# A change to a kernel

A Trainium2 kernel in raw Bass. Each change is traced through the code before it is run; then its result is given, and at the end why.

## The inputs

From the reference program:

~~~python
D_MODEL = 1024
BATCH = 1
SEQ = 512
DEPTH = 1
DEC_BATCH = 1
DEC_SEQ = 32
PAST_LEN = 128
CHUNK = 64
N_HEADS = D_MODEL // 128
HEAD_DIM = 64
V_DIM = 2 * HEAD_DIM
QK_WIDTH = N_HEADS * 2 * HEAD_DIM
V_WIDTH = N_HEADS * V_DIM
ROT_DIM = HEAD_DIM // 4
ROPE_THETA = 500000.0
ATTN_SCALE = HEAD_DIM ** -0.5
Q_BLOCK = 128
POOL_WINDOWS = (2, 4, 8, 16)
N_POOL_GROUPS = 4
POOL_WIDTH = D_MODEL // 2
POOL_GROUP_DIM = POOL_WIDTH // N_POOL_GROUPS
POOL_BUF = max(POOL_WINDOWS) - 1
N_EXPERT_GROUPS = 4
EXPERTS_PER_GROUP = 4
N_EXPERTS = N_EXPERT_GROUPS * EXPERTS_PER_GROUP
EXPERT_TOP_K = 2
EXPERT_HIDDEN = D_MODEL // 2
IN_WIDTH = POOL_WIDTH + 2 * QK_WIDTH + V_WIDTH + 2 * D_MODEL
IN_SPLITS = (POOL_WIDTH, POOL_WIDTH + QK_WIDTH, POOL_WIDTH + 2 * QK_WIDTH, POOL_WIDTH + 2 * QK_WIDTH + V_WIDTH)
RMS_EPS = 1e-6
kernel_name = 'hybrid_pool_diffattn_hiermoe_stream_step'
~~~

The reference program's inputs, by name, type and shape:

~~~text
x_prompt: float32 [1, 512, 1024]
x_sample: float32 [1, 32, 1024]
cache_k: float32 [1, 1, 128, 8, 128]
cache_v: float32 [1, 1, 128, 8, 128]
state_pool: float32 [1, 1, 15, 512]
norm_mix_g: float32 [1, 1024]
w_in: float32 [1, 1024, 5632]
b_gate: float32 [1, 2048]
lambda_q1: float32 [1, 64]
lambda_k1: float32 [1, 64]
lambda_q2: float32 [1, 64]
lambda_k2: float32 [1, 64]
subln_g: float32 [1, 128]
pool_w: float32 [1, 4, 128, 128]
pool_scale: float32 [1, 512]
w_pool_branch: float32 [1, 512, 1024]
w_attn_branch: float32 [1, 1024, 1024]
w_out: float32 [1, 1024, 1024]
norm_ffn_g: float32 [1, 1024]
w_router_group: float32 [1, 1024, 4]
b_router_group: float32 [1, 4]
w_router_expert: float32 [1, 4, 1024, 4]
b_router_expert: float32 [1, 4, 4]
w_expert_gate: float32 [1, 16, 1024, 512]
w_expert_up: float32 [1, 16, 1024, 512]
w_expert_down: float32 [1, 16, 512, 1024]
final_norm_g: float32 [1024]
~~~

## The kernel

This version passes the check below. Parts that the changes do not touch are left out, as marked.

~~~python
import math
from contextlib import ExitStack
import concourse.bass as bass
import numpy as np
from concourse import mybir
F32 = mybir.dt.float32
F32R = mybir.dt.float32r
I32 = mybir.dt.int32
ALU = mybir.AluOpType
ACT = mybir.ActivationFunctionType
AX = mybir.AxisListType
P = 128
D = 1024
KD = D // P
SEQ, DEC, PAST = 512, 32, 128
TOK = SEQ + DEC
HALF = TOK // 2
NT = 5
LAST = P - DEC
# ... lines 20 to 26 left out
EXPERTS, EG, EPG, HID = 16, 4, 4, 512
# ... lines 28 to 30 left out
TILES_PER_EXPERT = -(-TOK // P)
ROWS = TILES_PER_EXPERT * EXPERTS
TILE_COLS = TILES_PER_EXPERT + 1
TAIL = 2
NO_ROW = 2048
# ... lines 36 to 38 left out
RA, S, RM = 4, 4, 24
C_ID, C_COS, C_SIN, C_INV, C_TRI, C_ONE = 0, 128, 288, 448, 508, 636
C_IOTA, C_VAL, C_LIST, C_STEP, C_TILE, C_NONE, C_SLOT, C_W = (
    764, 780, 785, 795, 799, 805, 806, 934)
def constants():
    c = np.zeros((P, C_W), np.float32)
    c[:, C_ID:C_ID + P] = np.eye(P)
    pos = np.arange(NT * P).reshape(NT, P)
    pos[4] = np.concatenate([np.arange(SEQ - LAST, SEQ), PAST + np.arange(DEC)])
# ... lines 48 to 69 left out
def build(nc, a, o):
    base0 = nc.sbuf_base
    base0 = (base0 + 63) // 64 * 64
    K = 1024
    ends = [0]
    def at(name, off, shape, dt=F32):
        n = int(np.prod(shape[1:])) * 4
        ends[0] = max(ends[0], off + n)
        return nc.alloc_sbuf_tensor_at(name, shape, dt, offset=base0 + off)
    def region(off):
        pos = [off]
        def take(name, shape, dt=F32):
            t = at(name, pos[0], shape, dt)
            pos[0] += (int(np.prod(shape[1:])) * 4 + 31) // 32 * 32
            return t
        take.pos = pos
        return take
    with ExitStack() as ctx:
        sem = lambda n: ctx.enter_context(nc.semaphore(n))
        wh = at("wh", 0, [P, S, SLOT], F32R)
        wl = at("wl", 16 * K, [P, S, SLOT], F32R)
        x = at("x", 32 * K, [P, NT, D])
        small = region(52 * K)
        cst = small("cst", [P, C_W])
# ... lines 94 to 96 left out
        lamv = at("lamv", 98 * K, [P, 4, HD])
# ... lines 98 to 109 left out
        ratio = small("ratio", [P, 2])
        wgt = small("wgt", [P, NT, 2])
        idi = small("idi", [P, ROWS + 2], I32)
        ydi = small("ydi", [P, ROWS + 2], I32)
        wr = small("wr", [P, KD, EG + EXPERTS])
# ... lines 115 to 122 stand in the diff
        root15 = small("root15", [P, 1])
        HR = 58 * K + 64
        assert small.pos[0] <= HR, small.pos[0]
        hr = region(HR)
        qkv = hr("qkv", [P, NT, 384])
        E = [hr("E0", [P, 2, 384]), hr("E1", [P, 2, 512])]
        qh = hr("qh", [P, TOK], F32R)
        ql = hr("ql", [P, TOK], F32R)
        kh = hr("kh", [P, SEQ], F32R)
        kl = hr("kl", [P, SEQ], F32R)
# ... lines 133 to 138 left out
        assert hr.pos[0] <= 99 * K, hr.pos[0]
        dec = at("dec", 94 * K, [P, 2 * DEC * (KD + 1)], F32R)
# ... lines 141 to 146 left out
        dd = r1("dd", [P, NG, TOK])
        ddh = r1("ddh", [P, NG, TOK], F32R)
        ddl = r1("ddl", [P, NG, TOK], F32R)
        B1 = r1("B1", [P, NG, UW])
        r2 = region(HR)
        mh = r2("mh", [P, KD, TOK], F32R)
        ml = r2("ml", [P, KD, TOK], F32R)
        rsq = at("rsq", r2.pos[0], [P, D])
        gt = r2("gt", [P, 2, TOK])
        assert r2.pos[0] <= 99 * K
        r3 = region(HR)
        xg = r3("xg", [P, 2, D])
        xh = r3("xh", [P, KD, P], F32R)
        xl = r3("xl", [P, KD, P], F32R)
        slot_hot = at("slot_hot", r3.pos[0], [P, 2, NT, P], F32R)
        hid = r3("hid", [P, HID])
# ... lines 163 to 168 stand in the diff
        att = at("att", 99 * K, [P, NT, HEADS, P])
        r4 = region(100 * K + 512)
        plh = r4("plh", [P, NG, TOK], F32R)
        pll = r4("pll", [P, NG, TOK], F32R)
        hTh = at("hTh", 119 * K, [P, KD, TOK], F32R)
        hTl = at("hTl", 136 * K, [P, KD, TOK], F32R)
        mA = at("mA", 153 * K, [P, KD, TOK])
        U = at("U", 153 * K, [P, NG, UW])
        B2 = at("B2", 162 * K, [P, NG - 1, UW])
        gate = at("gate", 170 * K, [P, KD, TOK])
        rawA = at("rawA", 187 * K, [P, RA, SLOT])
        rawM = at("rawM", 99 * K, [P, RM, SLOT])
        r5 = region(195 * K)
# ... lines 182 to 188 left out
        ge = r5("ge", [P, 2, NT, TILE_COLS])
        lv = r5("lv", [P, ROWS])
        lw = r5("lw", [P, ROWS])
        rt = r5("rt", [P, 16, NT])
        assert r5.pos[0] <= 203 * K, r5.pos[0]
        woh = [at(f"woh{i}", o * K, [P, 2, SLOT], F32R) for i, o in enumerate((99, 119))]
        wol = [at(f"wol{i}", o * K, [P, 2, SLOT], F32R) for i, o in enumerate((107, 127))]
        hb = at("hb", 187 * K, [P, 2, D])
        item_hot = at("item_hot", 195 * K, [P, 2, NT, TILE_COLS, EXPERTS], F32R)
        fy = at("fy", 99 * K, [P, NT, D])
        ob = at("ob", 139 * K, [P, NT, D])
        fsq = at("fsq", 159 * K, [P, 2, D])
        sq15 = at("sq15", 167 * K, [P, D])
        gb = at("gb", 203 * K, [P, D])
        rot = at("rot", 203 * K, [P, 4, 160])
        fin = at("fin", 203 * K + 160, [P, NT, HEADS])
        clamped = at("clamped", 96 * K + 256, [P, NT, P])
        ckv = at("ckv", 203 * K + 3584, [P, 2, P])
        stt = at("stt", 116 * K, [16, POOLW])
        pst = at("pst", 203 * K, [P, 2, POOLW])
        assert ends[0] + base0 <= nc.sbuf_usable_end, (ends[0], base0, nc.sbuf_usable_end)
# ... lines 210 to 216 stand in the diff
        hi_done, lo_done, mm_done = sem("hi_done"), sem("lo_done"), sem("mm_done")
        dch, ach = sem("dve_chain"), sem("act_chain")
        ms_done, rt_done, xn_done, xt_mm, xt_hi, xt_lo = (sem(n) for n in (
            "ms_done", "root_done", "xn_done", "xt_mm", "xt_hi", "xt_lo"))
        st_in, st_mm, st_ev, pad_done = sem("state_in"), sem("state_mm"), sem("state_ev"), sem("pad_done")
        last_mm, ws_act, ws_dve, pool_done, dh_done, dl_done = (sem(n) for n in (
            "last_mm", "ws_act", "ws_dve", "pool_done", "pool_hi", "pool_lo"))
        out_done, lam_s, lam_e, lam_done = sem("out_done"), sem("lam_sums"), sem("lam_exp"), sem("lam_done")
        acc_mm, acc_ev, rope_done, vhi_done, vlo_done, ckv_in, kv_out = (sem(n) for n in (
            "acc_mm", "acc_ev", "rope_done", "vhi_done", "vlo_done", "ckv_in", "kv_out"))
        tr_mm, tr_hi, tr_lo, sc_mm, nb_done, exp_done, am_done, ta_mm, ath_done, atl_done, av_mm, av_ev = (
            sem(n) for n in ("tr_mm", "tr_hi", "tr_lo", "sc_mm", "nb_done", "exp_done", "am_done", "ta_mm",
                             "ath_done", "atl_done", "av_mm", "av_ev"))
        sq_done, cl_done, an_done, at_mm, at_hi, at_lo = sem("sq_done"), sem("clamp_done"), sem("an_done"), sem("at_mm"), sem("at_hi"), sem("at_lo")
        ab_sum, ab_hi, ab_lo, o_mm, o_ev = (sem(n) for n in (
            "ab_sum", "ab_hi", "ab_lo", "o_mm", "o_ev"))
        gb_in, h2_done, h2_mm, h2_ev, lg_mm, gd_done, ge_done, sel_done, pos_mm, hot_done, ls_mm, id_done, xg_clear = (
            sem(n) for n in ("gain_in", "h2_done", "h2_mm", "h2_ev", "lg_mm", "gd_done", "ge_done",
                             "sel_done", "pos_mm", "hot_done", "list_mm", "id_done", "xg_clear"))
        eps_done, warm_chain, dec_done = sem("eps_done"), sem("warm_chain"), sem("dec_done")
        cum_done, gb_mm, gb_ev, gate_done = sem("cum_done"), sem("gate_mm"), sem("gate_ev"), sem("gate_done")
        sp_go = sem("sp_go")
        m_raw = [sem(f"m_raw{i}") for i in range(RM)]
        m_hi, m_lo, m_mm, p_go, xg_mm, xg_hi, xg_lo = (sem(n) for n in (
            "m_hi", "m_lo", "m_mm", "pool_go", "xg_mm", "xg_hi", "xg_lo"))
        si_done, hid_done, hid_mm, hid_hi, hid_lo, y_ev = (sem(n) for n in (
            "silu_done", "hid_done", "hid_mm", "hid_hi", "hid_lo", "y_ev"))
        g_in = [sem(f"gather_in{i}") for i in range(2)]
        y_out = [sem(f"y_out{i}") for i in range(2)]
        Y0 = (3 * 16, 2 * 16)
        EXTRA = (ROWS - EXPERTS) // 2
# ... lines 248 to 257 stand in the diff
        def columns(w, c0, rows0, rows=4):
            return w[rows0 * P:(rows0 + rows) * P, c0:c0 + 256].rearrange("(k p) n -> p k n", p=P)
        ws, jobs = [], []
        def job(stage, i, views):
            jobs.append((stage, i, list(range(len(ws), len(ws) + len(views)))))
# ... lines 263 to 284 left out
        HALVES = (slice(0, HD), slice(HD, P))
# ... lines 286 to 318 left out
        def _(sp):
# ... lines 320 to 327 left out
            sp.dma_start(x[0:LAST, 4, :], xp[SEQ - LAST:SEQ]).then_inc(x_in[4], 16)
            sp.dma_start(x[LAST:P, 4, :], xs).then_inc(x_in[4], 16)
            for n in range(4):
                load(n, ws[n])
            sp.dma_start(cst[:, P:C_W], a["cst"][:, P:C_W]).then_inc(cst_in, 16)
            sp.dma_start(stt[0:BUF, :], a["state_pool"][0, 0]).then_inc(st_in, 16)
            sp.dma_start(bg[:], a["b_gate"][0].rearrange("(c p) -> p c", p=P), allow_slow_non_contiguous=True).then_inc(w_small, 16)
            sp.dma_start(psc[:], a["pool_scale"][0].rearrange("(c p) -> p c", p=P), allow_slow_non_contiguous=True).then_inc(w_small, 16)
# ... lines 336 to 350 left out
            def load_head(n, h, q):
                sp.wait_ge(lo_done, n - RA + 1)
                sp.sem_inc(sp_go, 1)
# ... lines 354 to 362 left out
            def head_loads(h):
                g = h - 1
                for q in range(4):
# ... lines 366 to 370 left out
                    if q == 0:
# ... lines 372 to 374 left out
                        sp.sem_inc(sp_go, 1)
                        for k in range(2):
                            sp.dma_start(ckv[:, k, :], a[("cache_k", "cache_v")[k]][0, 0, :, g + 1, :]).then_inc(ckv_in, 16)
            def head_out(g):
                sp.wait_ge(rope_done, g + 1)
                sp.sem_inc(sp_go, 1)
                for j, (dp, ds) in enumerate(((new_k, new_ks), (new_v, new_vs))):
                    c = slice(P * (j + 1), P * (j + 2))
                    sp.dma_start(dp[:, g, :].rearrange("(t p) c -> p t c", p=P), qkv[:, 0:4, c]).then_inc(kv_out, 16)
                    sp.dma_start(ds[:, g, :], qkv[LAST:P, 4, c]).then_inc(kv_out, 16)
# ... lines 385 to 418 left out
            for t in range(4):
                sp.dma_start(acc_rows[t * P:(t + 1) * P], x[:, t, :]).then_inc(acc_in, 16)
            sp.dma_start(acc_rows[SEQ:TOK], x[LAST:P, 4, :]).then_inc(acc_in, 16)
            for par in range(2):
                sp.wait_ge(y_out[par], Y0[par])
# ... lines 424 to 434 stand in the diff
                moe_load(slot, e, c)
            with sp.Fori(0, EXPERTS // 2 - 1) as ip:
                for par in range(2):
                    for c in range(12):
                        next_load(12 * par + c, 2 * ip + 2 + par, c, 24 * ip + 24 + 12 * par + c)
            sp.wait_ge(id_done, 1)
            more = sp.value_load(over[0:1, 0:1], min_val=0, max_val=1)
            with sp.If(more > 0):
                with sp.Fori(0, (ROWS - EXPERTS) // 2) as eh:
# ... lines 444 to 450 left out
            for t in range(4):
                sp.dma_start(fy[:, t], acc_rows[P * t:P * (t + 1)]).then_inc(fy_in[t], 16)
                if t == 0:
                    sp.dma_start(fy[LAST:P, 4], acc_rows[SEQ:TOK]).then_inc(fy_in[4], 16)
            for j, t in enumerate(FINAL):
                dst, r = (o["y_prompt"][0, t * P:(t + 1) * P], slice(0, P)) if t < 4 else (o["y_sample"][0], slice(LAST, P))
# ... lines 457 to 462 left out
        def _(pool):
            def gather(i, par, c=None):
                c = i if c is None else c
                pool.tensor_copy(idn[:, par:par + 1], idi[:, bass.ds(c, 1)]).then_inc(g_ch, 1)
                pool.wait_ge(g_ch, i + 1)
                pool.sem_inc(p_go, 1)
# ... lines 469 to 482 stand in the diff
                pool.wait_ge(s_ch, i + 1)
                pool.sem_inc(p_go, 1)
                pool.wait_ge(y_ev, 2 * i + 3)
                pool.sem_inc(p_go, 1)
                pool.wait_ge(y_out[1 - par], 16 * ip + Y0[1 - par] + 16 * par)
                pool.sem_inc(p_go, 1)
                pool.indirect_dma_start(acc_rows[:, :], bass.IndirectOffsetOnAxis(ap=ydn[:, par:par + 1], axis=0),
                                        yb[:, par, :], None, bounds_check=TOK - 1, oob_is_err=False,
                                        compute_op=ALU.add).then_inc(y_out[par], 16)
            for t in range(NT):
                pool.wait_ge(h2_done, t + 1)
                if t < 4:
                    pool.dma_start(h2d[t * P:(t + 1) * P], hb[:, t % 2, :]).then_inc(y_out[t % 2], 16)
                else:
# ... lines 497 to 512 stand in the diff
            def pair(ip, ahead=None):
                for par in range(2):
                    i = 2 * ip + par
                    c = None if ahead is None else ahead + par
                    pool.wait_ge(xg_mm, i + 1)
# ... lines 518 to 524 stand in the diff
            with pool.If(more > 0):
                with pool.Fori(EXPERTS // 2 - 1, ROWS // 2 - 1) as ip:
                    pair(ip)
            ip = pool.snap(more * EXTRA + EXPERTS // 2 - 1)
            pool.wait_ge(xg_mm, 2 * ip + 1)
            pool.sem_inc(p_go, 1)
            scatter(2 * ip, ip, 0, ROWS - 2)
            pool.wait_ge(y_out[0], 16 * ip + Y0[0] + 16)
            pool.sem_inc(p_go, 1)
# ... lines 534 to 540 stand in the diff
                                    yb[:, 0, :], None, bounds_check=SEQ - 1, oob_is_err=False).then_inc(y_out[1], 16)
            pool.indirect_dma_start(o["y_sample"][0], bass.IndirectOffsetOnAxis(ap=ids[:], axis=0),
                                    yb[:, 0, :], None, bounds_check=DEC - 1, oob_is_err=False).then_inc(y_out[1], 16)
        @block.scalar
        def _(act):
# ... lines 546 to 563 left out
            def root(rows, t, scratch, done, src=x):
# ... lines 565 to 567 left out
                nc.scalar.activation(rsx[rows, t:t + 1], rsx[rows, t:t + 1], ACT.Sqrt, scale=1.0 / D,
                                     bias=eps[rows]).then_inc(done, 1)
            roots, every, warms = [0], slice(0, P), [0]
# ... lines 571 to 575 left out
            act.dma_start(cst[:, C_ID:C_ID + P], a["cst"][:, C_ID:C_ID + P]).then_inc(id_in, 16)
# ... lines 577 to 655 left out
            def square(g, t):
                act.wait_ge(cl_done, 2 * g + (1 if t < 3 else 2))
                nc.scalar.activation(clamped[:, t, :], clamped[:, t, :], ACT.Square, scale=SQ_SCALE,
                                     accum_out=ssb[:, t, bass.ds(g, 1)]).then_inc(sq_done, 1)
            def step(g, s):
                if s < NT and not (isinstance(g, int) and g == 0):
                    square(g - 1, s)
                if s >= 2:
                    act.wait_ge(av_mm, NT * g + s - 1)
                    nc.scalar.activation(att[:, s - 2, g, :], ps[:, 7, 0:P], ACT.Copy,
                                         scale=rinv[:, s % 2, 0:1]).then_inc(av_ev, 1)
# ... lines 667 to 714 left out
            act.sem_inc(sq_done, NT)
# ... lines 716 to 749 left out
            nc.scalar.activation(rsa[:], rsa[:], ACT.Sqrt, scale=1.0 / P).then_inc(rt_done, 1)
# ... lines 751 to 753 left out
            for t in range(NT):
# ... lines 755 to 757 left out
                nc.scalar.activation(hTh[:, :, c0:c0 + n0].rearrange("p (b k) n -> p b k n", b=2), v,
                                     ACT.Copy, scale=sbg[:, 0:1]).then_inc(at_hi, 1)
# ... lines 760 to 780 left out
            nc.scalar.activation(rt[:, 8:13, :], rt[:, 8:13, :], ACT.Exp).then_inc(ge_done, 1)
# ... lines 782 to 787 left out
                else:
                    act.wait_ge(m_mm, n - S + 2)
                nc.scalar.activation(wh[:, c % S, :], rawM[:, slot, :], ACT.Copy).then_inc(m_hi, 1)
            def rows_hi(i, par):
# ... lines 792 to 800 stand in the diff
                    if c < 12:
                        m_hi_split(n0 + c, par, c, ip)
                    else:
                        m_hi_split(n0 + c, 1 - par, c - 12, ip + par)
                for c in range(3, 7):
                    ahead(c)
                for half in range(2):
                    act.wait_ge(m_mm, n0 + 4 * half + 5)
                    act.wait_ge(hid_done, 2 * i + half + 1)
                    nc.scalar.activation(hsl[:, 256 * half:256 * half + 256], ps[:, half, 0:256], ACT.Silu).then_inc(si_done, 1)
                    for c in ((7, 8) if half == 0 else (10,)):
                        ahead(c)
                    act.wait_ge(hid_mm, 2 * i + half + 1)
                    nc.scalar.activation(hh[:, 2 * half:2 * half + 2, :],
                                         ps[:, 4, 256 * half:256 * half + 256].rearrange("p (k n) -> p k n", k=2),
                                         ACT.Copy).then_inc(hid_hi, 1)
                    for c in ((9,) if half == 0 else (11, 12)):
                        ahead(c)
                if final:
                    return
                rows_hi(i + 1, 1 - par)
                for c in (13, 14):
# ... lines 823 to 832 stand in the diff
            act.wait_ge(id_done, 1)
            more = act.value_load(over[0:1, 0:1], min_val=0, max_val=1)
            rows_hi(0, 0)
            with act.Fori(0, EXPERTS // 2 - 1) as ip:
                for par in range(2):
                    item(ip, par)
            with act.If(more > 0):
                with act.Fori(EXPERTS // 2 - 1, ROWS // 2 - 1) as ip:
# ... lines 841 to 847 stand in the diff
                t = FINAL[j]
                r = every if t < 4 else slice(LAST, P)
                act.wait_ge(fy_in[t], 16)
                root(r, t, fsq[r, j % 2, :], f_rt, fy)
# ... lines 852 to 854 left out
            for b in range(2):
                hs = slice(512 * b, 512 * b + 512)
                act.wait_ge(y15_sum, b + 1)
                roots[0] += 1
                nc.scalar.activation(sq15[:, hs], yb[:, 1, hs], ACT.Square, accum_out=sum15[:, b:b + 1]).then_inc(ach, 1)
            act.wait_ge(rs15, 1)
            act.wait_ge(ach, roots[0])
            nc.scalar.activation(root15[:], sum15[:, 1:2], ACT.Sqrt, scale=1.0 / D, bias=sum15[:, 0:1]).then_inc(f_rt, 1)
            final_root(3)
            act.wait_ge(rs15, 2)
            nc.scalar.activation(yb[:, 0, 0:512], xg[:, 1, 0:512], ACT.Copy, scale=root15[:]).then_inc(y15_done, 1)
            final_root(4)
        @block.vector
        def _(dve):
            V = nc.vector
            links = [0]
            def link(ins, base=0):
                links[0] += 1
                ins.then_inc(dch, 1)
                dve.wait_ge(dch, base + links[0])
            def lo(n):
# ... lines 876 to 878 left out
                V.tensor_tensor(l[:, 0:w], rawA[:, n % RA, 0:w], h[:, 0:w].bitcast(F32),
                                ALU.subtract).then_inc(lo_done, 1)
# ... lines 881 to 890 left out
            V.memset(idi[:, ROWS:ROWS + 2], 0)
# ... lines 892 to 908 left out
            for t in range(NT):
# ... lines 910 to 915 left out
                V.tensor_tensor(ol, v, oh, ALU.subtract).then_inc(xt_lo, 1)
# ... lines 917 to 925 left out
            V.scalar_tensor_tensor(out=nlam[:], in0=lame[:, 1:2], scalar=-LAM_INIT, in1=lame[:, 0:1],
                                   op0=ALU.add, op1=ALU.subtract).then_inc(lam_done, 1)
# ... lines 928 to 951 left out
            for j, (stage, i, chunks) in enumerate(jobs):
# ... lines 953 to 959 left out
                if stage == "last":
                    dve.wait_ge(dh_done, 1)
                    V.tensor_tensor(ddl[:], dd[:], ddh[:].bitcast(F32), ALU.subtract).then_inc(dl_done, 1)
# ... lines 963 to 977 left out
            def lo_head(q, n, w=WH):
                sl = (H0 + q) % S
                dve.wait_ge(hi_done, n + 1)
                V.tensor_tensor(wl[:, sl, 0:w], rawA[:, sl, 0:w], wh[:, sl, 0:w].bitcast(F32),
                                ALU.subtract).then_inc(lo_done, 1)
            per_head = 1 + 4 * NT
            per_tail = 2
            def clamp(g, part, lk):
                tiles = slice(0, 3) if part == 0 else slice(3, NT)
                dve.wait_ge(av_ev, NT * g + (3 if part == 0 else NT))
# ... lines 988 to 990 left out
            def step(g, s, lk, join=None):
                if 1 <= s <= NT:
# ... lines 993 to 999 left out
                    V.scalar_tensor_tensor(out=a0, in0=a1, scalar=ratio[:, t % 2:t % 2 + 1], in1=a0,
                                           op0=ALU.mult, op1=ALU.add).then_inc(am_done, 1)
                if join is not None:
                    join_sample(join)
                if s < NT:
# ... lines 1005 to 1009 left out
                    V.scalar_tensor_tensor(out=nb[:, s % 2, :], in0=mx[:, s % 2, :], scalar=-SCALE, in1=shift[:],
                                           op0=ALU.mult, op1=ALU.add).then_inc(nb_done, 1)
                if 1 <= s <= NT:
                    kb = s if s < NT else 2
                    dve.wait_ge(ath_done, NT * g + s)
                    V.tensor_tensor(atl[:, 0:kb, :], ps[:, 7, 0:kb * P].rearrange("p (k n) -> p k n", k=kb),
                                    ath[:, 0:kb, :].bitcast(F32), ALU.subtract).then_inc(atl_done, 1)
                if s == NT:
                    clamp(g, 0, lk)
            def join_sample(g):
                dve.wait_ge(acc_ev, NT * (g + 1))
                V.tensor_tensor(qkv[LAST:P, 4, :], ps[2 * DEC:LAST, 4, 0:384], qkv[LAST:P, 4, :],
                                ALU.add).then_inc(dec_done, 1)
            def rope(g, lk):
# ... lines 1024 to 1034 left out
                V.tensor_tensor(x2, tmp[2], tmp[3], ALU.add).then_inc(rope_done, 1)
            def attend(g, nxt, lk):
                dve.wait_ge(vhi_done, g + 1)
                V.tensor_tensor(vl[:, 0:NT, :], qkv[:, :, 2 * P:3 * P], vh[:, 0:NT, :].bitcast(F32), ALU.subtract)
                V.tensor_tensor(vl[:, NT, :], ckv[:, 1, :], vh[:, NT, :].bitcast(F32), ALU.subtract).then_inc(vlo_done, 1)
                dve.wait_ge(tr_hi, 2 * g + 1)
                V.tensor_tensor(ql[:, 0:SEQ], ps[:, 5, :], qh[:, 0:SEQ].bitcast(F32), ALU.subtract)
                V.tensor_tensor(kl[:], ps[:, 6, :], kh[:].bitcast(F32), ALU.subtract).then_inc(tr_lo, 1)
                dve.wait_ge(tr_hi, 2 * g + 2)
                V.tensor_tensor(ql[:, SEQ:TOK], ps[:, 7, LAST:P], qh[:, SEQ:TOK].bitcast(F32), ALU.subtract)
                V.tensor_tensor(ktl[:], ps[:, 7, P:3 * P], kth[:].bitcast(F32), ALU.subtract).then_inc(tr_lo, 1)
# ... lines 1046 to 1088 left out
            V.tensor_scalar(rsa[:], rsa[:], P * EPS * SQ_SCALE, None, ALU.add).then_inc(ms_done, 1)
# ... lines 1090 to 1097 left out
            for t in range(NT + 1):
                if t:
                    dve.wait_ge(at_hi, t)
                    v, oh, ol = rows_lo(t - 1, 2 * ((t - 1) % 4))
                    V.scalar_tensor_tensor(out=ol, in0=v, scalar=sbg[:, 0:1], in1=oh, op0=ALU.mult,
                                           op1=ALU.subtract).then_inc(at_lo, 1)
            for m in range(4):
# ... lines 1105 to 1111 left out
                V.tensor_tensor(mA[:, 2 * m:2 * m + 2, :], mA[:, 2 * m:2 * m + 2, :], gt[:], ALU.add).then_inc(ab_sum, 1)
                dve.wait_ge(ab_hi, m + 1)
                V.tensor_tensor(ml[:, 2 * m:2 * m + 2, :], mA[:, 2 * m:2 * m + 2, :],
                                mh[:, 2 * m:2 * m + 2, :].bitcast(F32), ALU.subtract).then_inc(ab_lo, 1)
            split_to(NCH - 1)
            dve.wait_ge(gb_in, 32)
            for t in range(NT):
# ... lines 1119 to 1121 left out
                dve.sem_inc(o_ev, 1)
# ... lines 1123 to 1136 left out
            def first_max(src, n, m, onehot, scratch):
# ... lines 1138 to 1140 left out
                link(V.tensor_reduce(rt[:, 15, :], scratch, AX.X, ALU.min))
                link(V.tensor_tensor(onehot, iota[:, :, 0:n], bc(rt[:, 15, :], n), ALU.is_equal))
            gmax, m1, m2 = rt[:, 0, :], rt[:, 1, :], rt[:, 2, :]
            first_max(gl, EG, gmax, ra[0][:, :, 0:EG], ra[1][:, :, 0:EG])
            link(V.tensor_scalar(ra[0][:, :, 0:EG], ra[0][:, :, 0:EG], -NEG, NEG, ALU.mult, ALU.add))
            link(V.tensor_tensor(ra[1][:].rearrange("p t (g e) -> p t g e", g=EG), el.rearrange("p t (g e) -> p t g e", g=EG),
                                 ra[0][:, :, 0:EG].unsqueeze(3).broadcast_to([P, NT, EG, EPG]), ALU.add))
            first_max(ra[1][:], EXPERTS, m1, chosen[:, 0], ra[3][:])
            link(V.scalar_tensor_tensor(out=ra[2][:], in0=chosen[:, 0], scalar=2 * NEG, in1=ra[1][:], op0=ALU.mult, op1=ALU.add))
            first_max(ra[2][:], EXPERTS, m2, chosen[:, 1], ra[3][:])
            link(V.tensor_tensor(ra[1][:], chosen[:, 0], chosen[:, 1], ALU.add))
            V.tensor_tensor(ra[1][:], ra[1][:], bc(cst[:, C_VAL:C_VAL + NT], EXPERTS), ALU.mult).then_inc(sel_done, 1)
            dve.wait_ge(sel_done, 1)
            link(V.tensor_copy(cum[:, 1, :], ra[1][:, 0, :]))
            for t in range(1, NT):
                ins = V.tensor_tensor(cum[:, t + 1, :], cum[:, t, :], ra[1][:, t, :], ALU.add)
# ... lines 1157 to 1159 left out
            V.tensor_tensor(rt[:, 8:12, :].rearrange("p g t -> p t g"), gl, bc(gmax, EG), ALU.subtract)
            V.tensor_tensor(rt[:, 12, :], m2, m1, ALU.subtract).then_inc(gd_done, 1)
            kt = lambda r, n: r.unsqueeze(3).broadcast_to([P, 2, NT, n])
            row = lambda c, n: cst[:, c:c + n].unsqueeze(1).unsqueeze(1).broadcast_to([P, 2, NT, n])
            values = cst[:, C_LIST:C_LIST + 2 * NT].rearrange("p (k t) -> p k t", k=2)
            V.tensor_tensor(oht[:, :, :, TAIL:], chosen[:, :, :, :EXPERTS - TAIL], kt(values, EXPERTS - TAIL), ALU.mult)
            link(V.tensor_tensor(oht[:, :, :, :TAIL], chosen[:, :, :, EXPERTS - TAIL:], kt(values, TAIL), ALU.mult))
            dve.wait_ge(pos_mm, 1)
            pos = ps[:, 7, 0:NT * EXPERTS].rearrange("p (t e) -> p t e", t=NT).unsqueeze(1).broadcast_to([P, 2, NT, EXPERTS])
            link(V.tensor_tensor(chosen[:], chosen[:], pos, ALU.mult))
            link(V.tensor_reduce(pk[:], chosen[:], AX.X, ALU.add))
            link(V.tensor_tensor(ge[:, :, :, 0:4], kt(pk[:], 4), row(C_STEP, 4), ALU.is_ge))
            link(V.tensor_reduce(pj[:], ge[:, :, :, 0:4], AX.X, ALU.add))
            link(V.scalar_tensor_tensor(out=pk[:], in0=pj[:], scalar=float(-P), in1=pk[:], op0=ALU.mult, op1=ALU.add))
            link(V.tensor_tensor(ge[:], kt(pj[:], TILE_COLS), row(C_TILE, TILE_COLS), ALU.is_equal))
            for k in range(2):
                V.tensor_tensor(item_hot[:, k], ge[:, k].unsqueeze(3).broadcast_to([P, NT, TILE_COLS, EXPERTS]),
                                oht[:, k].unsqueeze(2).broadcast_to([P, NT, TILE_COLS, EXPERTS]), ALU.mult)
            for k in range(2):
                ins = V.tensor_tensor(slot_hot[:, k], pk[:, k].unsqueeze(2).broadcast_to([P, NT, P]),
                                      cst[:, C_SLOT:C_SLOT + P].unsqueeze(1).broadcast_to([P, NT, P]), ALU.is_equal)
# ... lines 1181 to 1201 stand in the diff
                def ahead(c):
                    if final and c >= 12:
                        return
                    slot = (12 * par + c) % RM
                    dve.wait_ge(m_hi, n0 + c + 1)
                    V.tensor_tensor(wl[:, c % S, :], rawM[:, slot, :], wh[:, c % S, :].bitcast(F32),
                                    ALU.subtract).then_inc(m_lo, 1)
                for c in range(3, 7):
                    ahead(c)
                for half in range(2):
                    hs = slice(256 * half, 256 * half + 256)
                    kk = slice(2 * half, 2 * half + 2)
                    dve.wait_ge(si_done, 2 * i + half + 1)
                    V.tensor_tensor(hid[:, hs], ps[:, half, 256:512], hsl[:, hs], ALU.mult).then_inc(hid_done, 1)
                    for c in ((7, 8) if half == 0 else (10,)):
                        ahead(c)
                    dve.wait_ge(hid_hi, 2 * i + half + 1)
                    V.tensor_tensor(hl[:, kk, :], ps[:, 4, hs].rearrange("p (k n) -> p k n", k=2),
                                    hh[:, kk, :].bitcast(F32), ALU.subtract).then_inc(hid_lo, 1)
                    for c in ((9,) if half == 0 else (11, 12)):
                        ahead(c)
                if final:
                    return
                rows(i + 1)
                for c in (13, 14):
                    ahead(c)
            def rows(i):
                dve.wait_ge(xg_hi, i + 1)
                V.tensor_tensor(xl[:].rearrange("p (b k) n -> p b k n", b=2),
                                ps[:, 2:4, :].rearrange("p b (k n) -> p b k n", k=4),
                                xh[:].bitcast(F32).rearrange("p (b k) n -> p b k n", b=2), ALU.subtract).then_inc(xg_lo, 1)
            for c in range(3):
# ... lines 1234 to 1239 stand in the diff
                for par in range(2):
                    item(ip, par)
            with dve.If(more > 0):
                with dve.Fori(EXPERTS // 2 - 1, ROWS // 2 - 1) as ip:
                    for par in range(2):
                        item(ip, par)
            ip = dve.snap(more * EXTRA + EXPERTS // 2 - 1)
            item(ip, 0)
            item(ip, 1, final=True)
            def final_rows(j):
                t = FINAL[j]
                r = slice(0 if t < 4 else LAST, P)
                dve.wait_ge(f_rt, j + (1 if j < 3 else 2))
                link(V.reciprocal(rsx[r, t:t + 1], rsx[r, t:t + 1]))
                V.scalar_tensor_tensor(out=ob[r, t, :], in0=fy[r, t, :], scalar=rsx[r, t:t + 1], in1=gb[r],
                                       op0=ALU.mult, op1=ALU.mult).then_inc(f_done, 1)
            dve.wait_ge(gb_in, 48)
# ... lines 1257 to 1267 stand in the diff
            dve.wait_ge(ach, LAST_SQUARES)
            V.tensor_scalar(sum15[:, 0:1], sum15[:, 0:1], 1.0 / D, EPS, ALU.mult, ALU.add).then_inc(rs15, 1)
            dve.wait_ge(f_rt, 4)
            V.reciprocal(root15[:], root15[:]).then_inc(rs15, 1)
            dve.wait_ge(rs15, 2)
            V.tensor_scalar(yb[:, 0, 512:D], xg[:, 1, 512:D], root15[:], None, ALU.mult).then_inc(y15_done, 1)
# ... lines 1274 to 1276 left out
        def _(pe):
            T = nc.tensor
            def three(out, sh, sl, mh_, ml_, start, stop, **kw):
                T.matmul(out, sh, mh_, start=start, stop=False, **kw)
                T.matmul(out, sh, ml_, start=False, stop=False, **kw)
                return T.matmul(out, sl, mh_, start=False, stop=stop, **kw)
            pe.wait_ge(id_in, 16)
            for t in range(NT):
# ... lines 1285 to 1287 left out
                for k in range(KD):
                    ins = T.transpose(ps[:, X_BANKS[t] + k // 4, P * (k % 4):P * (k % 4 + 1)],
                                      xn[:, t % 2, P * k:P * k + P], id_m)
                ins.then_inc(xt_mm, 1)
            def stationary(chunk_ids, banks, rhs_h, rhs_l, k_first, k_last):
                k = k_first
                for n in chunk_ids:
                    pe.wait_ge(lo_done, n + 1)
                    sl = n % S
                    for kk in range(4):
                        for c in range(2):
                            wc = slice(256 * kk + P * c, 256 * kk + P * (c + 1))
                            for h in range(2):
                                tc = slice(HALF * h, HALF * (h + 1))
# ... lines 1302 to 1306 left out
            def first_columns():
                for h in range(2):
                    tc = slice(HALF * h, HALF * (h + 1))
# ... lines 1310 to 1391 left out
            def turn(g):
# ... lines 1393 to 1404 left out
                T.transpose(ps[:, 7, 2 * P:3 * P], ckv[:, 0, :], id_m).then_inc(tr_mm, 1)
# ... lines 1406 to 1514 left out
            def turn_rows(t):
# ... lines 1516 to 1518 left out
                for k in range(KD):
                    ins = T.transpose(ps[:, 4 + k // 4, P * (k % 4):P * (k % 4 + 1)], hb[:, t % 2, P * k:P * k + P], id_m)
                ins.then_inc(h2_mm, 1)
            def logits(t):
                pe.wait_ge(h2_ev, t + 1)
                for k in range(KD):
                    ins = T.matmul(ps[:, 6, 20 * t:20 * t + 20], h2T[:, k, :], wr[:, k, :], start=(k == 0), stop=(k == KD - 1))
                ins.then_inc(lg_mm, 1)
            for t in range(NT):
# ... lines 1528 to 1530 left out
                for m in range(2):
                    for q in range(4):
# ... lines 1533 to 1537 left out
                        for kk in range(2):
                            wc = slice(512 * kk, 512 * kk + 512)
# ... lines 1540 to 1548 left out
            ones, tri = cst[:, C_ONE:C_ONE + P], cst[:, C_TRI:C_TRI + P]
            T.matmul(ps[:, 7, 0:NT * EXPERTS], tri, ra[1][:].rearrange("p t e -> p (t e)"), start=True, stop=False,
                     skip_group_check=True)
            pe.wait_ge(cum_done, 1)
            T.matmul(ps[:, 7, 0:NT * EXPERTS], ones, cum[:, 0:NT, :].rearrange("p t e -> p (t e)"), start=False, stop=True,
                     skip_group_check=True)
            T.matmul(ps[:, 7, NT * EXPERTS:(NT + 1) * EXPERTS], ones, cum[:, NT, :], start=True, stop=True,
                     skip_group_check=True).then_inc(pos_mm, 1)
            for k in range(2):
                pe.wait_ge(hot_done, k + 1)
                for t in range(NT):
                    ins = T.matmul(ps[:, 4, 0:ROWS], slot_hot[:, k, t, :],
# ... lines 1561 to 1566 stand in the diff
                for k in range(KD):
                    ins = T.transpose(ps[:, 2 + k // 4, P * (k % 4):P * (k % 4 + 1)], xg[:, par, P * k:P * k + P], id_m)
                ins.then_inc(xg_mm, 1)
            def item(ip, par, final=False):
                i = 2 * ip + par
                n0 = 24 * ip + 12 * par
                def up(c):
                    pe.wait_ge(m_lo, n0 + c + 1)
                    for kk in range(2):
                        k = 2 * (c % 4) + kk
                        wc = slice(512 * kk, 512 * kk + 512)
                        ins = three(ps[:, c // 4, :], xh[:, k, :], xl[:, k, :], wh[:, c % S, wc], wl[:, c % S, wc],
                                    k == 0, k == KD - 1)
                    ins.then_inc(m_mm, 1)
                def turn_hidden(half):
                    pe.wait_ge(hid_done, 2 * i + half + 2)
                    for k in range(2 * half, 2 * half + 2):
                        ins = T.transpose(ps[:, 4, P * k:P * k + P], hid[:, P * k:P * k + P], id_m)
                    ins.then_inc(hid_mm, 1)
                def down(k, banks=(0, 1)):
                    c = 8 + k
                    pe.wait_ge(m_lo, n0 + c + 1)
                    for b in banks:
                        wc = slice(512 * b, 512 * b + 512)
                        ins = three(ps[:, 5 + b, :], hh[:, k, :], hl[:, k, :], wh[:, c % S, wc], wl[:, c % S, wc],
                                    k == 0, k == 3)
                    if not (final and k == 2):
                        ins.then_inc(m_mm, 1)
                pe.wait_ge(xg_lo, i + 1)
                pe.wait_ge(hid_done, 2 * i + 1)
                for c in range(6):
                    up(c)
                turn_hidden(0)
                up(6)
                up(7)
                pe.wait_ge(hid_lo, 2 * i + 1)
                pe.wait_ge(y_ev, 2 * i + 1)
                down(0)
                turn_hidden(1)
                down(1)
                if not final:
                    gathered(ip + par, 1 - par, i + 1)
                pe.wait_ge(hid_lo, 2 * i + 2)
                for banks in ((0,), (1,)) if final else ((0, 1),):
                    down(2, banks)
                    down(3, banks)
            pe.sem_inc(m_mm, 1)
            pe.wait_ge(id_done, 1)
# ... lines 1615 to 1651 left out
~~~

## The check

Each version is built for the chip and then run in the instruction-level simulator with its race detector on. The run must end, and the outputs must be finite and agree with the reference within bounds. A version can fail by a data race, a semaphore race, a deadlock, NaN or inf, wrong values, a read of memory that it has not written, or a refusal by the build. The simulator fills memory that was never written with NaN and refuses most reads of bytes that still belong to an earlier tile. The race detector takes semaphore waits and drains, with what follows from them, as order. Queue order serves between TensorE's matmuls and transposes, except in the row-tile case below; on another engine it does not order a compute instruction's write after an earlier compute instruction's read, whatever the distance. It also counts as data races, when nothing orders them, two engines on one PSUM bank and 32-partition quadrant, reads included; two matmuls from different row tiles of one tiling mode into one bank and quadrant; and two Pool instructions in which different Q7 cores both read or both write the same 16 partitions, the cores being counted from each operand's start partition. A wait on an engine's compute instruction covers its earlier compute instructions. Most reads of SBUF or PSUM bytes last written under another tensor's name are refused, padding included.

## Change 1, to the kernel above

~~~diff
--- before.py
+++ after.py
@@ -115,8 +115,8 @@
         rb = small("rb", [P, EG + EXPERTS])
         idn = small("idn", [P, 2], I32)
         ydn = at("ydn", 98 * K + 128, [P, 2], I32)
-        idw = at("idw", 98 * K, [P, 2], I32)
-        wsl = at("wsl", 98 * K + 64, [P, 2])
+        wgh = at("wgh", 98 * K, [P, NT, 2], F32R)
+        wgl = at("wgl", 98 * K + 64, [P, NT, 2])
         over = small("over", [P, 1], I32)
         ids = small("ids", [P, 1], I32)
         sum15 = small("sum15", [P, 2])
@@ -163,6 +163,7 @@
         hsl = r3("hsl", [P, HID])
         hh = r3("hh", [P, 4, P], F32R)
         hl = r3("hl", [P, 4, P], F32R)
+        item_w = at("item_w", r3.pos[0], [P, 2, 2, NT, TILE_COLS * EXPERTS], F32R)
         yb = r3("yb", [P, 2, D])
         oht = r3("oht", [P, 2, NT, EXPERTS])
         assert r3.pos[0] <= 99 * K, r3.pos[0]
@@ -210,7 +211,6 @@
         ps = ctx.enter_context(nc.psum_tensor("ps", [P, 8, 512], F32))
         h2d = nc.dram_tensor("h2_rows", [TOK, D], F32, kind="Internal").ap()
         acc_rows = nc.dram_tensor("sum_rows", [TOK, D], F32, kind="Internal").ap()
-        wd = nc.dram_tensor("pair_weights", [2 * TOK, 1], F32, kind="Internal").ap()
         id_in, cst_in, w_small, x_in = sem("id_in"), sem("cst_in"), sem("w_small"), [sem(f"x_in{t}") for t in range(NT)]
         raw_in = [sem(f"raw_in{i}") for i in range(RA)]
         raw_h = [sem(f"raw_head{i}") for i in range(RA)]
@@ -248,10 +248,10 @@
         LAST_SQUARES = 2 * NT + 3 + 1
         fy_in = [sem(f"fy_in{i}") for i in range(NT)]
         f_out, f_rt, f_done = (sem(n) for n in ("f_out", "f_root", "f_done"))
-        acc_in, wgt_done, wd_out = sem("acc_in"), sem("wgt_done"), sem("wd_out")
+        ids_done = sem("ids_done")
+        acc_in, wgt_done, lw_mm, lw_done = sem("acc_in"), sem("wgt_done"), sem("lw_mm"), sem("lw_done")
         y15_sum, rs15, y15_done = sem("last_sum"), sem("last_scale"), sem("last_done")
-        ws_in = [sem(f"ws_in{i}") for i in range(2)]
-        g_ch, s_ch, w_ch = sem("gather_copy"), sem("scatter_copy"), sem("weight_copy")
+        g_ch, s_ch = sem("gather_copy"), sem("scatter_copy")
         id_m = cst[:, C_ID:C_ID + P]
         col = lambda t: slice(P * t, P * t + P) if t < 4 else slice(TOK - P, TOK)
         w_in = a["w_in"][0]
@@ -424,11 +424,7 @@
             sp.wait_ge(h2_mm, NT)
             for s in (RM - 2, RM - 1):
                 moe_load(s, 1, s % 12)
-            sp.wait_ge(wgt_done, 1)
-            sp.dma_start(wd[0:2 * SEQ].rearrange("(t p k) o -> p t (k o)", p=P, k=2), wgt[:, 0:4, :],
-                         allow_slow_non_contiguous=True).then_inc(wd_out, 16)
-            sp.dma_start(wd[2 * SEQ:2 * TOK].rearrange("(p k) o -> p (k o)", k=2), wgt[LAST:P, 4, :],
-                         allow_slow_non_contiguous=True).then_inc(wd_out, 16)
+            sp.wait_ge(g_in[0], 16)
             def next_load(slot, e, c, n):
                 sp.wait_ge(m_lo, n - RM + 1)
                 sp.sem_inc(sp_go, 1)
@@ -469,14 +465,6 @@
                 pool.indirect_dma_start(xg[:, par, :], None, h2d[:, :],
                                         bass.IndirectOffsetOnAxis(ap=idn[:, par:par + 1], axis=0),
                                         bounds_check=TOK - 1, oob_is_err=False).then_inc(g_in[par], 16)
-            def weights(i, par, c=None):
-                c = i if c is None else c
-                pool.tensor_copy(idw[:, par:par + 1], ydi[:, bass.ds(c, 1)]).then_inc(w_ch, 1)
-                pool.wait_ge(w_ch, i + 1)
-                pool.sem_inc(p_go, 1)
-                pool.indirect_dma_start(wsl[:, par:par + 1], None, wd[:, :],
-                                        bass.IndirectOffsetOnAxis(ap=idw[:, par:par + 1], axis=0),
-                                        bounds_check=2 * TOK - 1, oob_is_err=False).then_inc(ws_in[par], 16)
             def scatter(i, ip, par, c=None):
                 c = i if c is None else c
                 pool.tensor_copy(ydn[:, par:par + 1], idi[:, bass.ds(c, 1)]).then_inc(s_ch, 1)
@@ -497,16 +485,12 @@
                     pool.dma_start(h2d[SEQ:TOK], hb[LAST:P, t % 2, :]).then_inc(y_out[t % 2], 16)
             pool.wait_ge(o_mm, NT)
             pool.memset(xg[:], 0.0).then_inc(xg_clear, 1)
-            pool.memset(wsl[:], 0.0).then_inc(xg_clear, 1)
-            pool.wait_ge(xg_clear, 2)
+            pool.wait_ge(xg_clear, 1)
             for par in range(2):
                 pool.wait_ge(y_out[par], Y0[par])
             pool.wait_ge(id_done, 1)
             gather(0, 0)
             gather(1, 1)
-            pool.wait_ge(wd_out, 32)
-            weights(0, 0)
-            weights(1, 1)
             pool.wait_ge(acc_in, 16 * NT)
             pool.wait_ge(id_done, 1)
             more = pool.value_load(over[0:1, 0:1], min_val=0, max_val=1)
@@ -518,7 +502,6 @@
                     pool.sem_inc(p_go, 1)
                     gather(i + 2, par, c)
                     scatter(i, ip, par)
-                    weights(i + 2, par, c)
             with pool.Fori(0, EXPERTS // 2 - 2) as ip:
                 pair(ip)
             pair(EXPERTS // 2 - 2, pool.snap(more * -2 * EXTRA + ROWS - 2))
@@ -534,7 +517,7 @@
             pool.indirect_dma_start(xg[:, 0, :], None, acc_rows[:, :],
                                     bass.IndirectOffsetOnAxis(ap=idi[:, ROWS - 1:ROWS], axis=0),
                                     bounds_check=TOK - 1, oob_is_err=False).then_inc(g_in[0], 16)
-            pool.wait_ge(wgt_done, 2)
+            pool.wait_ge(ids_done, 1)
             pool.wait_ge(f_out, 16 * NT)
             pool.wait_ge(y15_done, 2)
             pool.indirect_dma_start(o["y_prompt"][0], bass.IndirectOffsetOnAxis(ap=idi[:, ROWS - 1:ROWS], axis=0),
@@ -792,9 +775,10 @@
                 act.wait_ge(xg_mm, i + 1)
                 nc.scalar.activation(xh[:].rearrange("p (b k) n -> p b k n", b=2),
                                      ps[:, 2:4, :].rearrange("p b (k n) -> p b k n", k=4), ACT.Copy).then_inc(xg_hi, 1)
-            def item(ip, par, final=False):
+            def item(ip, par, row=None, final=False):
                 i = 2 * ip + par
                 n0 = 24 * ip + 12 * par
+                row = bass.ds(i, 1) if row is None else slice(row, row + 1)
                 def ahead(c):
                     if final and c >= 12:
                         return
@@ -823,10 +807,10 @@
                     ahead(c)
                 act.wait_ge(m_mm, n0 + 13)
                 act.wait_ge(y_out[par], Y0[par] + 16 * ip)
-                act.wait_ge(ws_in[par], 16 * ip + 16)
+                act.wait_ge(lw_done, 1)
                 for b in range(2):
                     nc.scalar.activation(yb[:, par, 512 * b:512 * b + 512], ps[:, 5 + b, :], ACT.Copy,
-                                         scale=wsl[:, par:par + 1]).then_inc(y_ev, 1)
+                                         scale=lw[:, row]).then_inc(y_ev, 1)
             for c in range(3):
                 m_hi_split(c, 0, c, 0, first=True)
             act.sem_inc(y_ev, 1)
@@ -841,7 +825,7 @@
                     for par in range(2):
                         item(ip, par)
             ip = act.snap(more * EXTRA + EXPERTS // 2 - 1)
-            item(ip, 0)
+            item(ip, 0, ROWS - 2)
             item(ip, 1, final=True)
             warm(ACT.Sqrt)
             def final_root(j):
@@ -1181,21 +1165,28 @@
                 ins.then_inc(hot_done, 1)
             link(V.tensor_reduce(rt[:, 7, 0:1], ps[:, 7, 80:96], AX.X, ALU.max))
             V.tensor_scalar(over[:], rt[:, 7, 0:1], float(P), None, ALU.is_gt)
-            dve.wait_ge(ls_mm, 1)
-            link(V.tensor_scalar(lv[:], ps[:, 4, 0:ROWS], 0.5, cst[:, C_NONE:C_NONE + 1], ALU.is_lt, ALU.mult))
-            link(V.scalar_tensor_tensor(out=ydi[:, 0:ROWS], in0=ps[:, 4, 0:ROWS], scalar=-1.0, in1=lv[:], op0=ALU.add, op1=ALU.add))
-            V.tensor_scalar(idi[:, 0:ROWS], ydi[:, 0:ROWS], 1, None, ALU.logical_shift_right).then_inc(id_done, 1)
             dve.wait_ge(ge_done, 1)
             link(V.tensor_reduce(rt[:, 3, :], rt[:, 8:12, :].rearrange("p g t -> p t g"), AX.X, ALU.add))
             link(V.tensor_scalar(rt[:, 4, :], rt[:, 12, :], 1.0, None, ALU.add))
             link(V.tensor_tensor(rt[:, 4, :], rt[:, 4, :], rt[:, 3, :], ALU.mult))
             link(V.reciprocal(rt[:, 4, :], rt[:, 4, :]))
             link(V.tensor_copy(wgt[:, :, 0], rt[:, 4, :]))
-            V.tensor_tensor(wgt[:, :, 1], rt[:, 4, :], rt[:, 12, :], ALU.mult).then_inc(wgt_done, 1)
-            link(V.tensor_scalar(lw[:, 0:1], ps[:, 4, ROWS - 1:ROWS], 2.0 * SEQ + 0.5, 2.0 * NO_ROW, ALU.is_lt, ALU.mult))
-            link(V.scalar_tensor_tensor(out=ids[:], in0=ps[:, 4, ROWS - 1:ROWS], scalar=-2.0 * SEQ - 1, in1=lw[:, 0:1],
-                                        op0=ALU.add, op1=ALU.add))
-            V.tensor_scalar(ids[:], ids[:], 1, None, ALU.logical_shift_right).then_inc(wgt_done, 1)
+            link(V.tensor_tensor(wgt[:, :, 1], rt[:, 4, :], rt[:, 12, :], ALU.mult))
+            link(V.tensor_copy(wgh[:], wgt[:]))
+            link(V.tensor_tensor(wgl[:], wgt[:], wgh[:].bitcast(F32), ALU.subtract))
+            dve.wait_ge(ls_mm, 1)
+            link(V.tensor_scalar(lv[:], ps[:, 4, 0:ROWS], 0.5, cst[:, C_NONE:C_NONE + 1], ALU.is_lt, ALU.mult))
+            link(V.scalar_tensor_tensor(out=ydi[:, 0:ROWS], in0=ps[:, 4, 0:ROWS], scalar=-1.0, in1=lv[:], op0=ALU.add, op1=ALU.add))
+            V.tensor_scalar(idi[:, 0:ROWS], ydi[:, 0:ROWS], 1, None, ALU.logical_shift_right).then_inc(id_done, 1)
+            for part, w in ((0, wgh[:].bitcast(F32)), (1, wgl[:])):
+                for k in range(2):
+                    ins = V.scalar_tensor_tensor(out=item_w[:, part, k], scalar=0.5,
+                                                 in0=item_hot[:, k].bitcast(F32).rearrange("p t j e -> p t (j e)"),
+                                                 in1=w[:, :, k].unsqueeze(2).broadcast_to([P, NT, TILE_COLS * EXPERTS]),
+                                                 op0=ALU.is_gt, op1=ALU.mult)
+            ins.then_inc(wgt_done, 1)
+            link(V.tensor_scalar(ids[:], ydi[:, ROWS - 1:ROWS], -2.0 * SEQ, None, ALU.add))
+            V.tensor_scalar(ids[:], ids[:], 1, None, ALU.logical_shift_right).then_inc(ids_done, 1)
             def item(ip, par, final=False):
                 i = 2 * ip + par
                 n0 = 24 * ip + 12 * par
@@ -1234,6 +1225,8 @@
                 dve.wait_ge(m_hi, c + 1)
                 V.tensor_tensor(wl[:, c, :], rawM[:, c, :], wh[:, c, :].bitcast(F32), ALU.subtract).then_inc(m_lo, 1)
             dve.sem_inc(hid_done, 1)
+            dve.wait_ge(lw_mm, 1)
+            V.tensor_copy(lw[:], ps[:, 4, ROWS:2 * ROWS]).then_inc(lw_done, 1)
             rows(0)
             more = dve.value_load(over[0:1, 0:1], min_val=0, max_val=1)
             with dve.Fori(0, EXPERTS // 2 - 1) as ip:
@@ -1257,11 +1250,10 @@
             for j in range(2):
                 final_rows(j)
             dve.wait_ge(g_in[0], 16 * ip + 32)
-            dve.wait_ge(ws_in[1], 16 * ip + 16)
             for b in range(2):
                 hs = slice(512 * b, 512 * b + 512)
                 dve.wait_ge(m_mm, 24 * ip + 24 + b)
-                V.scalar_tensor_tensor(out=yb[:, 1, hs], in0=ps[:, 5 + b, :], scalar=wsl[:, 1:2], in1=xg[:, 0, hs],
+                V.scalar_tensor_tensor(out=yb[:, 1, hs], in0=ps[:, 5 + b, :], scalar=lw[:, ROWS - 1:ROWS], in1=xg[:, 0, hs],
                                        op0=ALU.mult, op1=ALU.add).then_inc(y15_sum, 1)
             dve.wait_ge(y15_sum, 2)
             link(V.tensor_tensor(xg[:, 1, :], yb[:, 1, :], gb[:], ALU.mult))
@@ -1561,6 +1553,13 @@
                                    item_hot[:, k, t].rearrange("p j e -> p (j e)")[:, TAIL:TAIL + ROWS],
                                    start=(k == t == 0), stop=(k == 1 and t == NT - 1))
             ins.then_inc(ls_mm, 1)
+            pe.wait_ge(wgt_done, 1)
+            for part in range(2):
+                for k in range(2):
+                    for t in range(NT):
+                        ins = T.matmul(ps[:, 4, ROWS:2 * ROWS], slot_hot[:, k, t, :], item_w[:, part, k, t, TAIL:TAIL + ROWS],
+                                       start=(part == k == t == 0), stop=(part == k == 1 and t == NT - 1))
+            ins.then_inc(lw_mm, 1)
             def gathered(ip, par, i):
                 pe.wait_ge(g_in[par], 16 * (ip + 1))
                 pe.wait_ge(xg_lo, i)
~~~

### Trace

1. The hunks in order.
 - Tensors: `idw`, `wsl` go; `wgh` (F32R) at 98K and `wgl` at 98K+64 come, each [P,5,2].
 - `item_w` [P,2,2,5,96] F32R is laid on `yb`'s start.
 - DRAM `wd` goes.
 - Semaphores: `wd_out`, `ws_in`, `w_ch` go; `ids_done`, `lw_mm`, `lw_done` come.
 - SP: the two `wd` stores go; a wait `g_in[0]` >= 16 comes.
 - Pool: `weights` and its calls go, the `wsl` memset goes, `xg_clear` is waited at 1, and the tail waits `ids_done`.
 - ACT: `item` gains `row`, waits `lw_done`, scales by `lw[:, row]`.
 - DVE: router weights move before the id work; splits, `item_w`, new `ids`, and a copy into `lw` from bank 4 columns 80:160.
 - DVE tail: scalar is `lw[:, 79]`.
 - PE: twenty matmuls into bank 4, columns 80:160.

2. Sizes. `TILES_PER_EXPERT` = 5, `ROWS` = 80, `TILE_COLS` = 6, so 96 columns. `item_w` is 2*2*5*96*4 = 7680 B. From HR = 58K+64: `xg` ends 66K+64, `xh` 70K+64, `xl` 74K+64, then `hid`, `hsl`, `hh`, `hl` end at 82K+64. `yb` takes 8192 B from there and `oht` starts at 90K+64. `item_w` ends inside `yb`, so `oht` is untouched and no limit moves.

3. Does `item_w` overwrite something live? The earlier tenant is `ml` (75K+64 to 92K+64), read by PE's output projection. DVE already puts `slot_hot` and `oht` on these bytes, but that alone proves nothing. DVE consumes logits published by `lg_mm`, after the projection in PE's order, and also waits `ls_mm`, the list matmuls issued after it. That closes the old reads.

4. Does `yb` get written while PE still reads `item_w`? ACT's first `yb` write waits `m_mm` >= 13, PE increments issued after the `lw_mm` matmuls, and also `lw_done`, which follows DVE's `wait_ge(lw_mm, 1)`. Scatter reads `yb` only after `y_ev`. Ordered.

5. `slot_hot` (74K+64 to 79K+64) now lives longer, under `hid`, `hsl` and half of `hh`. DVE writes `hid` after `dve.wait_ge(lw_mm, 1)`. ACT writes `hsl` only after `hid_done` >= 2i+half+1 and `m_mm` >= 5, the latter from PE's `up` calls behind the new matmuls. `hh` waits `hid_mm`. No early overwrite.

6. `wgh` at 98K to 98K+40, `wgl` at 98K+64 to 98K+104, `ydn` at 98K+128: disjoint. Under them lay `lamv` and `clamped` (96K+256 to 98K+768), done with before the normalised heads were transposed. `gt` ends at 96K+320. Both new tensors are fully written before being read, each under `link`.

7. Is `lw` still intact during the expert loop? It lies in r5, 195K to 203K. `rawM` is 99K to 195K; `gb` begins at 203K; `fy`, `ob`, `fsq`, `sq15` lie below 171K. `rawA` covers r5 but belongs to the earlier phase. It survives.

8. Bank 4. DVE reads columns 0:80 for `lv` and `ydi`; PE's new matmuls wait `wgt_done`, raised on the last `item_w` write, later on DVE. The first matmul's start flag clears the bank's written bits, not data, and the list group is complete. DVE's copy of 80:160 waits `lw_mm`. PE's next bank-4 write is `turn_hidden(0)`, behind `hid_done` >= 2: one from the `sem_inc`, the second from a DVE product after the copy. PE's item also waits `xg_lo` >= 1, from `rows(0)`, after the copy. The early `sem_inc(hid_done, 1)` therefore releases nothing too soon.

9. Old `ids` read PSUM column 79; the new one reads `ydi[:, 79]`, linked before. A decode slot 1024+2s+k gives 2s+k, shifted to s. A prompt slot gives a negative number, and the logical shift makes it near 2^31. Does that write wrongly? The Trainium skill's vector operand page has logical shifts act on the raw 32-bit lane, so zero enters at the top; the result exceeds DEC-1 and is dropped under `oob_is_err=False`. Empty slots depend on the `C_NONE` constant, whose fill line is left out; the in-place shift is linked.

10. Values. `item_hot` holds list numbers, at least 1 where used (`ydi` subtracts 1), so `is_gt` 0.5 yields the mask. The ninety-six duplicate rows of tile 4 must already carry zero there, or the id sums would be wrong. Their weights come from real copies of prompt rows, hence finite. High and low parts through the same slot matmul give nearly full precision. All of columns 2:82 are written.

11. Column mapping. Items 0 to 13 used column i; `bass.ds(i,1)` matches. With `more` = 0, items 14 and 15 used columns 78, 79; with `more` = 1, items 14 to 77 use their own and the last two use 78, 79. `item(ip, 0, ROWS - 2)` and `lw[:, ROWS - 1:ROWS]` agree with both.

12. Removed waits. Did `ws_in[1]` protect `yb[:, 1]` at the DVE tail? The extra gather behind `g_in[0]` >= 16*ip+32 is issued after `scatter(2 * ip, ip, 0, ...)`, which waits `y_out[1]` >= 16*ip+32: every odd scatter landed. Count: ip+1 even gathers plus one. The `xg_clear` wait of 1 matches one memset. `ids_done` replaces `wgt_done` 2.

13. Cycles? SP's `g_in[0]` needs gather 0, which needs `id_done`, the `y_out` stores and `xg_clear`. `id_done` needs `ge_done` and `ls_mm`; `ge_done` needs `gd_done`, raised earlier by DVE. PE waits `wgt_done` after issuing `ls_mm`. None needs SP's later loads, since all 24 slots are requested first. The second even gather follows PE's use of the first, so 16 is always met by gather 0.

14. Operand rules. `item_w` is produced as F32R; `scalar_tensor_tensor` has shapes [P,5,96] throughout and both inputs start at partition 0. PE reads SBUF and writes 320 B within one bank. ACT's `scale=lw[:, bass.ds(i,1)]` is a [P,1] pointer at a register offset; a register-offset `accum_out` exists in `square`, yet the Trainium skill does not say whether a scale may have one. Residual doubt.

15. DVE same-engine reads: `item_hot` was written before later linked instructions. `lw` is read at the tail after linked steps and `m_mm` waits, themselves behind `y_ev` and `lw_done`. Ordered.

16. Weighing: no fault follows from the printed lines. The riskiest access is `item_w` and the longer-lived `slot_hot` under expert buffers, closed by `dve.wait_ge(lw_mm, 1)` and ACT's `m_mm` and `lw_done` waits. Left over are the dynamic scale operand and the huge dropped index. The forecast is a pass.

Verdict before the run: it passes the check (chance of passing: 82 in 100).

### Result

The version passed the check.

## Why change 1 passed

A near version failed with a data race:

~~~text
PsumBankConflict: PSUM bank conflict (core 0): PE WRITE(ps) and the earlier DVE READ(ps) both use PSUM bank 4, partitions 0-31, and nothing orders them: the earlier instruction is DVE instruction #630 and engine PE is only synchronized with DVE instructions through #629.
Prior Instruction I-3560 : DVE TensorScalarPtr out=[dt.float32@lv_140_set:[[80, 128], [1, 1]]] in=[dt.float32@ps_set+2127:[[4096, 128], [1, 1]], 1024.5, 4096] op0=AluOpType.is_lt reverse0=False op1=AluOpType.mult reverse1=False apply_transpose=False is_tensor_scalar_addr=False is_scalar_tensor_tensor=False is_tensor_tensor_scan=False negate_second_output=False  update:S[dve_chain]++1
[cut]
~~~

From that version to this one:

~~~diff
--- before.py
+++ after.py
@@ -1186,7 +1186,5 @@
                                                  op0=ALU.is_gt, op1=ALU.mult)
             ins.then_inc(wgt_done, 1)
-            link(V.tensor_scalar(lv[:, 0:1], ps[:, 4, ROWS - 1:ROWS], 2.0 * SEQ + 0.5, 2.0 * NO_ROW, ALU.is_lt, ALU.mult))
-            link(V.scalar_tensor_tensor(out=ids[:], in0=ps[:, 4, ROWS - 1:ROWS], scalar=-2.0 * SEQ - 1, in1=lv[:, 0:1],
-                                        op0=ALU.add, op1=ALU.add))
+            link(V.tensor_scalar(ids[:], ydi[:, ROWS - 1:ROWS], -2.0 * SEQ, None, ALU.add))
             V.tensor_scalar(ids[:], ids[:], 1, None, ALU.logical_shift_right).then_inc(ids_done, 1)
             def item(ip, par, final=False):
~~~

The easiest place to break is PSUM bank 4. PE's new matmuls write `ps[:, 4, ROWS:2 * ROWS]` in the same bank from which DVE reads the id list in columns 0 to 79. PE starts after `pe.wait_ge(wgt_done, 1)`, raised on the last `item_w` write, so every DVE read of bank 4 must come before that increment or wait for the matmuls.

The reads for `lv` and `ydi` come before it. The later copy into `lw` is behind `dve.wait_ge(lw_mm, 1)`. The read for `ids` is gone: it now takes `ydi[:, ROWS - 1:ROWS]` from SBUF.

The near version kept `ps[:, 4, ROWS - 1:ROWS]` as the input of the `lv[:, 0:1]` instruction, after `ins.then_inc(wgt_done, 1)`. Its message names that read: offset 2127 is 4*512 + 79. PE was synchronized through DVE instruction #629 and the read is #630. The columns differ, but the check's rule counts two engines on one bank and 32-partition quadrant, reads included. The Trainium skill's PSUM page says the same of the chip, where such a collision raises `PSUM_COLLISION`. The second removed line read the bank too, but the message does not name it.

The trace in hindsight. The forecast was right. Step 8 decided it, by placing the 0:80 reads before `wgt_done` and the 80:160 copy after `lw_mm`. Step 9 saw that `ids` left PSUM, but did not say that the bank order depends on it. Step 7 did not mention that `item_hot` also starts at 195K and now lives until `item_w` is built. `ge` is read while `item_hot` is written, and `lv`, `lw` and `rt` follow `ge` in r5, so they likely lie clear of it. Step 9's `C_NONE` fill and step 10's zero duplicate rows rested on left-out lines. The pass settles, for build and simulator, step 14's register-offset scale and step 9's large dropped index; a chip is not run.

To carry over. When a change adds matmuls into unused columns of a PSUM bank, check that every other engine's read anywhere in that bank and quadrant either precedes the increment the matmuls wait on or waits for the matmuls, small late reads after that increment included.
